# A change to a kernel

A Trainium2 kernel in raw Bass. Each change is traced through the code before it is run; then its result is given, and at the end why.

## The inputs

From the reference program:

~~~python
D_MODEL = 1024
BATCH = 1
SEQ = 256
DEPTH = 2
DEC_BATCH = 8
DEC_SEQ = 8
PAST_LEN = 2048
PAGE_SIZE = 128
GLA_HEADS = 4
GLA_DK = 64
GLA_DV = 128
GLA_RANK = 16
GLA_TAU = 16.0
GLA_CHUNK = 64
SB_HEADS = 4
SB_DIM = 64
SB_BLOCK = 128
SB_BIAS_INIT = -8.0
CONV_CH = 256
CONV_WIDTH = 31
D_FF = 2816
EPS = 1e-6
GLA_QK = GLA_HEADS * GLA_DK
GLA_V = GLA_HEADS * GLA_DV
SB_W = SB_HEADS * SB_DIM
MIX_WIDTH = GLA_V + SB_W + CONV_CH
IN_SIZES = (GLA_QK, GLA_QK, GLA_V, GLA_V, GLA_RANK, SB_W, SB_W, SB_W, 2 * CONV_CH)
IN_COLS = sum(IN_SIZES)
kernel_name = "hymba_gla_stickbreak_conformer_macaron_step"
_drawn_inputs = setup_inputs
def setup_inputs(seed: int = 0) -> dict:
    key = jax.random.key(seed)
    keys = jax.random.split(key, 32)
    f32 = jnp.float32
    nrm = lambda i, shape, scale: jax.random.normal(keys[i], shape, f32) * scale
    gain = lambda i, shape: 1.0 + 0.02 * jax.random.normal(keys[i], shape, f32)
    n_pages = PAST_LEN // PAGE_SIZE
    n_used = DEC_BATCH * n_pages
    n_pool = n_used + (n_used + 3) // 4
    page_table = jax.random.permutation(keys[4], n_pool)[:n_used].reshape(DEC_BATCH, n_pages).astype(jnp.int32)
    L, D, F = DEPTH, D_MODEL, D_FF
    return {
        'x_prompt': nrm(0, (BATCH, SEQ, D), 1.0),
        'x_sample': nrm(1, (DEC_BATCH, DEC_SEQ, D), 1.0),
        'cache_sb_k': nrm(2, (L, n_pool, PAGE_SIZE, SB_HEADS, SB_DIM), 1.0),
        'cache_sb_v': nrm(3, (L, n_pool, PAGE_SIZE, SB_HEADS, SB_DIM), 1.0),
        'page_table': page_table,
        'state_gla': nrm(5, (L, DEC_BATCH, GLA_HEADS, GLA_DK, GLA_DV), 1.0),
        'state_conv': nrm(6, (L, DEC_BATCH, CONV_WIDTH - 1, CONV_CH), 0.5),
        'ffn1_norm_pre': gain(7, (L, D)),
        'ffn1_norm_post': gain(8, (L, D)),
        'ffn1_w_gate': nrm(9, (L, D, F), D ** -0.5),
        'ffn1_w_up': nrm(10, (L, D, F), D ** -0.5),
        'ffn1_w_down': nrm(11, (L, F, D), F ** -0.5),
        'mix_norm_pre': gain(12, (L, D)),
        'mix_norm_post': gain(13, (L, D)),
        'w_in': nrm(14, (L, D, IN_COLS), D ** -0.5),
        'gla_w_a2': nrm(15, (L, GLA_RANK, GLA_QK), GLA_RANK ** -0.5),
        'gla_b_a': nrm(16, (L, GLA_QK), 0.1),
        'gla_norm': gain(17, (L, GLA_V)),
        'sb_bias': SB_BIAS_INIT + nrm(28, (L, SB_HEADS), 0.1),
        'conv_w': nrm(18, (L, CONV_WIDTH, CONV_CH), CONV_WIDTH ** -0.5),
        'conv_b': nrm(19, (L, CONV_CH), 0.02),
        'conv_norm_g': gain(20, (L, CONV_CH)),
        'conv_norm_b': nrm(21, (L, CONV_CH), 0.02),
        'w_out': nrm(22, (L, MIX_WIDTH, D), MIX_WIDTH ** -0.5),
        'ffn2_norm_pre': gain(23, (L, D)),
        'ffn2_norm_post': gain(24, (L, D)),
        'ffn2_w_gate': nrm(25, (L, D, F), D ** -0.5),
        'ffn2_w_up': nrm(26, (L, D, F), D ** -0.5),
        'ffn2_w_down': nrm(27, (L, F, D), F ** -0.5),
    }
def setup_inputs(seed=0):
    import zlib
    import numpy as np
    out = dict(_drawn_inputs(seed))
    spreads = {}
    factors = {'ffn1_norm_post': 2.881,
     'gla_norm': 14.361,
     'sb_bias': 8.0,
     'conv_norm_g': 16.857,
     'conv_norm_b': 16.859,
     'ffn2_norm_pre': 3.912,
     'ffn2_norm_post': 16.243,
     'mix_norm_post': 3.111}
    for name, (base, spread) in spreads.items():
        noise = np.random.default_rng([zlib.crc32(name.encode()), seed]).standard_normal(out[name].shape)
        drawn = base * np.exp(spread * noise) if base else spread * noise
        out[name] = __import__('jax').numpy.asarray(drawn.astype(out[name].dtype))
    for name, factor in factors.items():
        out[name] = (out[name] * factor).astype(out[name].dtype)
    return out
~~~

## The kernel

This version passes the check below. Parts that the changes do not touch are left out, as marked.

~~~python
from contextlib import ExitStack, contextmanager
import numpy as np
import concourse.bass as bass
from concourse import mybir
ALU = mybir.AluOpType
ACT = mybir.ActivationFunctionType
F32 = mybir.dt.float32
F32R = mybir.dt.float32r
U8 = mybir.dt.uint8
I32 = mybir.dt.int32
P = 128
D = 1024
# ... lines 13 to 16 left out
TP = 256
DB, DT = 8, 8
TS = DB * DT
# ... lines 20 to 25 stand in the diff
DV = 128
TAPS = 31
HALO = TAPS - 1
EXT = HALO + TP + DB * (HALO + DT)
EPS = 1e-6
NEG = -1e30
# ... lines 32 to 42 left out
NIN = len(UNITS_IN)
U_FFN = 2 * FT + 3 * KD
U_IN = U_FFN
U_OUT = U_IN + NIN
U_FFN2 = U_OUT + KD
U_END = U_FFN2 + U_FFN
PAR = {}
# ... lines 50 to 56 left out
def constants():
    i = np.arange(P)
    parts, at, n = [], {}, 0
    def put(name, a):
        nonlocal n
        full = np.zeros((P, a.shape[1]), np.float32)
        full[:a.shape[0]] = a
        at[name] = (n, n + a.shape[1])
        n += a.shape[1]
        parts.append(full)
# ... lines 67 to 71 left out
    put("from_here", (i[:, None] >= i[None, :]).astype(np.float32))
    seg = np.ones(T)
# ... lines 74 to 86 stand in the diff
    level[:, 0] = np.eye(P)
    for n_, w in enumerate(LEVELS):
# ... lines 89 to 95 left out
sq_ready sq_used r_ready h_ready h_hi h_lo x_ready gate_act gate_up gu_hi gu_lo f_ready fsq_ready ss_done post_mean
zin_act zin_dve qb_clear cst_turned cst_placed out_turned out_placed_act out_placed_dve
# ... lines 98 to 107 stand in the diff
        self.eng, self.own, self.count, self.last = eng, own, {}, None
        self.per, self.turn = {}, 0
    def __call__(self, ins, sem=None):
        sem = self.own if sem is None else sem
        ins.then_inc(sem, 1)
        self.count[sem.name] = self.count.get(sem.name, 0) + 1
        self.last = (sem, self.count[sem.name])
        return ins
    def settle(self):
        sem, n = self.last
        per = self.per.get(sem.name, 0)
        self.eng.wait_ge(sem, self.turn * per + n if per else n)
    @contextmanager
    def repeat(self, start, stop, per):
        before = dict(self.count)
        self.per = {s.name: k for s, k in per}
        with self.eng.Fori(start, stop) as i:
            self.turn = i - start
            yield i
        for name, n in self.count.items():
            if n != before.get(name, 0):
                assert n - before.get(name, 0) == self.per.get(name), (name, n, before.get(name), self.per.get(name))
                self.count[name] = before.get(name, 0) + self.per[name] * (stop - start)
        self.last = (self.last[0], self.count[self.last[0].name])
        self.per, self.turn = {}, 0
def build(nc, ins, outs):
    stack = ExitStack()
    top = [nc.sbuf_base + 31 & ~31]
    def sb(name, shape, dt=F32, at=None):
        size = int(np.prod(shape[1:])) * (1 if dt == U8 else 4)
        size = size + 31 & ~31
        where = top[0] if at is None else at[0]
        if at is None:
            top[0] += size
        else:
            at[0] += size
        return nc.alloc_sbuf_tensor_at(name, shape, dt, offset=where)
# ... lines 145 to 150 left out
    level = sb("level", [P, 8, P], U8)
    xT = sb("xT", [P, KD, T])
# ... lines 153 to 160 stand in the diff
    rs = sb("rs", [P, T])
    rln = sb("rln", [P, T])
    ht = sb("ht", [P, 2, T])
    parn = sb("parn", [P, P])
    par = sb("par", [P, NPAR])
    sbb = sb("sbb", [P, H])
    wa2 = sb("wa2", [16, 256])
    pages = sb("pages", [1, DB * PAGES], I32)
# ... lines 169 to 174 left out
    end_ffn = a[0]
    a = [base]
    qs = sb("qs", [P, 2, T], at=a)
    ks = sb("ks", [P, 2, T], at=a)
# ... lines 179 to 190 stand in the diff
    gk = sb("gk", [P, 2, T], at=a)
    gv = sb("gv", [P, NT, 512], at=a)
# ... lines 193 to 209 left out
    end_a = a[0]
    a = [both]
# ... lines 212 to 230 stand in the diff
    def cst_(name, rows=P, cols=None):
        lo, hi = AT[name]
        return const[0:rows, lo:hi if cols is None else lo + cols]
    bank = [stack.enter_context(nc.psum_tensor(f"bank{i}", [P, 512], F32)) for i in range(8)]
# ... lines 235 to 241 stand in the diff
            sp_.dma_start(const[:, :], ins["const"]).then_inc(sm["const_loaded"], 16)
            sp_.dma_start(level_in[:, :], ins["level"]).then_inc(sm["const_loaded"], 16)
            sp_.dma_start(pages[:, :], ins["page_table"].rearrange("(o b) n -> o (b n)", o=1)).then_inc(sm["const_loaded"], 16)
            sp_.dma_start(xn[:, 0:2, :], ins["x_prompt"].rearrange("o (n p) d -> p (o n) d", p=P)).then_inc(sm["x_loaded"], 16)
            sp_.dma_start(xn[0:TS, 2, :], ins["x_sample"].rearrange("b t d -> (b t) d")).then_inc(sm["x_loaded"], 16)
# ... lines 247 to 272 left out
    with nc.Fori(0, L) as layer:
        one = bass.ds(layer, 1)
# ... lines 275 to 280 stand in the diff
                def load(u, src, n, static=True, first=False):
                    slot = (u if isinstance(u, int) else u[0]) % SLOTS
                    if isinstance(u, int):
                        if u >= SLOTS:
                            sp_.wait_ge(sm["w_lo"], u - SLOTS + 1)
                    else:
                        sp_.wait_ge(sm["w_lo"], u[1] + (u[0] - SLOTS + 1))
                    sp_.dma_start(raw[:, slot, 0:n, :], src).then_inc(w_loaded[slot], 16)
                def cols(w, k0, n, c):
                    src = w[one, k0 * P:(k0 + n) * P, c if isinstance(c, bass.DynSlice) else slice(c, c + P)]
# ... lines 291 to 307 left out
                ffn(0, ins["ffn1_w_gate"], ins["ffn1_w_up"], ins["ffn1_w_down"])
                for m, (_, _, c) in enumerate(UNITS_IN):
# ... lines 310 to 337 stand in the diff
            @block.gpsimd
            def _(pool):
# ... lines 340 to 357 left out
                so = sm["state_out"]
                for name, t in (("k", skn), ("v", svn)):
                    pool.dma_start(outs["prompt_sb_" + name][one].rearrange("l o (n p) h d -> p (l o n) (h d)", p=P), t[:, 0:2, :]).then_inc(so, 16)
                    pool.dma_start(outs["sample_sb_" + name][one].rearrange("l b t h d -> (l b t) (h d)"), t[0:TS, 2, :]).then_inc(so, 16)
                pool.dma_start(outs["prompt_conv_state"][one].rearrange("l o k c -> (l o k) c"), cso[0:HALO, 2, :]).then_inc(so, 16)
                for g in range(2):
                    pool.dma_start(outs["sample_conv_state"][one, 4 * g:4 * g + 4].rearrange("l b k c -> (l b k) c"), cso[0:4 * HALO, g, :]).then_inc(so, 16)
                pool.wait_ge(sm["st_done"], 16)
                for p_ in range(2):
# ... lines 367 to 375 stand in the diff
                def product(out, pairs, width=T, m=P):
                    last = None
# ... lines 378 to 515 left out
                for b in range(DB):
                    for h in range(H):
                        r, p_ = head(h)
                        c0 = (b % 2) * 256 + p_ * DV
# ... lines 520 to 522 left out
                for h in range(H):
# ... lines 524 to 536 left out
                    for b in range(DB):
                        c0 = TP + DT * b
# ... lines 539 to 541 left out
                for h in range(H):
                    pe.wait_ge(sm["o_sq"], h + 1)
                    pe.matmul(bank[h][:, 0:T], cst_("mean_dv"), osq[:, h, :], start=True, stop=True).then_inc(sm["o_mean"], 1)
# ... lines 545 to 549 left out
                pe.wait_ge(sm["conv_v"], 2)
# ... lines 551 to 559 stand in the diff
                    pe.matmul(bank[2 * (h % 2)][:, p_ * P:(p_ + 1) * P], ks[r, p_, P:TP], qs[r, p_, P:TP], start=True, stop=True)
                    last = pe.matmul(bank[2 * (h % 2) + 1][:, p_ * TP:(p_ + 1) * TP], ks[r, p_, 0:P], qs[r, p_, 0:TP], start=True, stop=True)
                last.then_inc(sm["pz_prod"], 1)
                pe.wait_ge(sm["pz_sp"], 1)
# ... lines 564 to 566 left out
                for p_ in range(2):
                    o = bank[5 + p_][:, :].rearrange("p (h t) -> p h t", h=2)[:, :, P:TP]
# ... lines 569 to 577 stand in the diff
                    c0 = p_ * TP
                    pe.matmul(bank[7][r, c0:c0 + TP], svn[:, 0, h * DK:(h + 1) * DK],
                              ps_z[:, 1 + p_, (h % 2) * TP:(h % 2 + 1) * TP], start=True, stop=False, skip_group_check=True)
# ... lines 581 to 635 stand in the diff
                    unit(U_OUT + n, bank[4 + n % 2][:, 0:T], hh, hl, KD, first_wait=sm["mix_lo"] if n == 0 else None)
# ... lines 637 to 639 left out
            def _(act):
                A = Steps(act, sm["act_step"])
# ... lines 642 to 677 left out
                def evac_f(c, n, u, i=None, unguarded=False):
                    add = 0 if i is None else 4 * i
# ... lines 680 to 685 left out
                    src = fT[:, n, :] if i is None else fT[:, bass.ds(i * 4 + n, 1), :].rearrange("p a t -> p (a t)")
# ... lines 687 to 691 left out
                def ffn(k, U0):
                    c = 2 * k
                    pre_norm(c)
                    def pair(i, u, n, peeled):
                        for t in range(2):
                            c0, v = u(2 * t)
# ... lines 698 to 705 left out
                            dst = guh[:, t, :] if peeled else guh[:, bass.ds(i * 2 + t, 1), :].rearrange("p a t -> p (a t)")
# ... lines 707 to 728 left out
                for g in range(2):
                    for c in range(2):
                        dst = ext[:, c, HALO + TP:].rearrange("p (b t) -> p b t", b=DB)[:, 4 * g:4 * g + 4, 0:HALO]
# ... lines 732 to 748 left out
                act.wait_ge(sm["qb_clear"], 1)
# ... lines 750 to 757 stand in the diff
                exp_ln()
# ... lines 759 to 797 left out
                act.wait_ge(sm["zn_neg"], 1)
                A(nsa(tn[:, :, :], tn[:, :, :], ACT.Exp))
                A.settle()
                A(nsa(tn[:, :, :], tn[:, :, :], ACT.Ln, bias=1.0), sm["zn_l"])
                act.wait_ge(sm["pz_lw"], 3)
# ... lines 803 to 833 stand in the diff
                    A(nsa(hh[:, j, 0:T], fT[:, j, :], ACT.Copy), sm["mix_hi"])
                act.wait_ge(sm["mix_lo"], KD)
# ... lines 836 to 841 left out
            def _(dve):
                V = Steps(dve, sm["dve_step"])
# ... lines 844 to 877 left out
                        V(dve.scalar_tensor_tensor(ht[:, j % 2, :], fT[:, j, :], par[:, g0 + j:g0 + j + 1], rs[:, :], ALU.mult, ALU.mult), sm["dve_step"])
# ... lines 879 to 885 left out
                def ffn(k, U0):
# ... lines 887 to 889 left out
                    def pair(i, u, peeled):
                        for t in range(2):
# ... lines 892 to 894 left out
                            c0, v = u(2 * t + 1)
# ... lines 896 to 928 left out
                dve.wait_ge(sm["w_used"], U_IN)
# ... lines 930 to 936 stand in the diff
                def conv(k):
                    V.settle()
                    for c in range(2):
                        w = par[:, PAR["conv_w"] + 2 * k + c:PAR["conv_w"] + 2 * k + c + 1]
                        bias = par[:, PAR["conv_b"] + c:PAR["conv_b"] + c + 1]
# ... lines 942 to 1012 left out
                def place(n_):
                    for i, n in enumerate(level_tiles(n_)):
# ... lines 1015 to 1017 left out
                        for h2 in range(2):
                            scores = bank[2 * ((used[n_] + i) % 3) + h2][0:rows, 0:2 * P].rearrange("p (h t) -> p h t", h=2)
# ... lines 1020 to 1046 left out
                for b in range(DB):
                    for p_ in range(2):
                        c0 = (b % 2) * 256 + p_ * DV
# ... lines 1050 to 1064 left out
                for h in range(H):
                    bias = sbb[:, h:h + 1]
                    V(dve.scalar_tensor_tensor(ps_z[:, 0, h * P:(h + 1) * P], bank[2 * (h % 2)][:, h // 2 * P:(h // 2 + 1) * P], bias, cst_("causal"), ALU.add, ALU.add))
                    c0 = (h % 2) * TP
                    o, i = ps_z[:, 1 + h // 2, c0:c0 + TP], bank[2 * (h % 2) + 1][:, h // 2 * TP:(h // 2 + 1) * TP]
                    V(dve.scalar_tensor_tensor(o[:, 0:P], i[:, 0:P], bias, cst_("causal"), ALU.add, ALU.add))
                    V(dve.tensor_scalar(o[:, P:TP], i[:, P:TP], bias, None, ALU.add))
# ... lines 1072 to 1131 stand in the diff
                for j in range(KD):
                    dve.wait_ge(sm["mix_hi"], j + 1)
                    V(dve.tensor_tensor(hl[:, j, 0:T], fT[:, j, :], hh[:, j, 0:T].bitcast(F32), ALU.subtract), sm["mix_lo"])
# ... lines 1135 to 1141 left out
    with nc.Block() as block:
# ... lines 1143 to 1156 left out
                    dve.tensor_copy(xn[0:rows, n, g * 512:(g + 1) * 512], bank[2 * n + g][0:rows, :]).then_inc(sm["y_placed"], 1)
        @block.sync
        def _(sp_):
# ... lines 1160 to 1162 left out
            sp_.wait_ge(sm["y_placed"], 6)
            sp_.dma_start(outs["y_sample"].rearrange("b t d -> (b t) d"), xn[0:TS, 2, :]).then_inc(sm["x_stored"], 16)
            sp_.wait_ge(sm["x_stored"], 48)
    stack.close()
O_BANK = (6, 7, 4, 5)
KT_SEM = ("kt_act", "kt_dve")
def head(h):
# ... lines 1170 to 1191 stand in the diff
        "ffn2_norm_post", "ffn2_w_gate", "ffn2_w_up", "ffn2_w_down"]
_OUTS = [("y_prompt", (1, TP, D)), ("y_sample", (DB, DT, D)), ("prompt_sb_k", (L, 1, TP, H, DK)),
# ... lines 1194 to 1197 left out
def kernel(**inputs):
# ... lines 1199 to 1203 left out
    ins = {name[3:]: nc.dram_tensor(name, a.shape, mybir.dt.from_np(a.dtype), kind="ExternalInput").ap()
# ... lines 1205 to 1209 left out
~~~

## The check

Each version is built for the chip and then run in the instruction-level simulator with its race detector on. The run must end, and the outputs must be finite and agree with the reference within bounds. A version can fail by a data race, a semaphore race, a deadlock, NaN or inf, wrong values, a read of memory that it has not written, or a refusal by the build. The simulator fills memory that was never written with NaN and refuses most reads of bytes that still belong to an earlier tile.

## Change 1, to the kernel above

~~~diff
--- before.py
+++ after.py
@@ -20,6 +20,7 @@
 T = TP + TS
 TPAD = 384
 NT = 3
+G = 4
 PAGES = 16
 H = 4
 DK = 64
@@ -74,13 +75,12 @@
     seg[[0, P]] = 0
     seg[TP::DT] = 0
     put("gla_keep", np.tile(seg, (P, 1)))
-    page = np.ones((32, PAGES))
-    page[:, PAGES - 1] = 0
-    put("page_keep", np.tile(page.reshape(-1), (P, 1)))
     put("causal", np.where(i[:, None] < i[None, :], 0, NEG))
     b, t = i[:TS] // DT, i[:TS] % DT
-    cb, ct = i // 16, i % 8
-    put("new_mask", np.where((b[:, None] == cb[None, :]) & (t[:, None] < ct[None, :]), 0, NEG))
+    qbatch, qhead, qt_ = i // 32, i // DT % H, i % DT
+    mask = [np.where((b[None, :] == G * g + qbatch[:, None]) & (t[None, :] < qt_[:, None]), 0, NEG) for g in range(DB // G)]
+    put("new_mask", np.concatenate(mask, 1))
+    put("head_of", (qhead[:, None] == np.arange(H)[None, :]).astype(np.float32))
     put("batch_of", (b[:, None] == np.arange(DB)[None, :]).astype(np.float32))
     put("eps", np.full((P, 1), EPS))
     level = np.zeros((P, 8, P), np.int32)
@@ -98,10 +98,11 @@
 loga_pre loga_x loga_neg loga_l b_ready qk_d qk_e qk_ready qk_used att_done khat_d khat_e khat_ready
 knat_turned knat_ready knm_ready s1_prod st_prod s1_ready s2_ready st_done o_prod o_sq o_mean o_r o_done
 conv_packed conv_y conv_mean conv_d conv_v conv_var conv_r conv_n conv_done
-qb_ready pz_prod pz_neg pz_l pz_sp pz_cum pz_lw pz_w po_prod po_done
-zn_prod zn_neg zn_l zn_sp zn_cum zn_lw wn_ready sn_ready
-k_loaded0 k_loaded1 v_loaded0 v_loaded1 kt_turned kt_act kt_dve kt_used z_prod z_placed z_neg z_l sf_ready cum_prod
-lw_ready w_ready o_ready so_done mix_hi mix_lo y_turned y_placed
+qb_ready pz_prod pz_neg pz_l pz_sp pz_cum pz_lw pz_w po_done
+zn_prod zn_neg zn_l zn_lw wn_ready
+zn_s wn_turned wn_placed
+k_loaded0 k_loaded1 v_loaded kt_turned kt_act kt_dve kt_used z_placed z_l lw_ready w_ready wt_turned wt_placed v_used
+po_prod oq_placed oq_turned so_done mix_hi mix_lo y_turned y_placed
 """
 class Steps:
     def __init__(self, eng, own):
@@ -153,8 +154,10 @@
     raw = sb("raw", [P, SLOTS, 8, P])
     w_h = sb("w_h", [P, SLOTS, 8, P], F32R)
     w_l = sb("w_l", [P, SLOTS, 8, P], F32R)
+    h_at = top[0]
     hh = sb("hh", [P, KD, TPAD], F32R)
     hl = sb("hl", [P, KD, TPAD], F32R)
+    h_end = top[0]
     fT = sb("fT", [P, KD, T])
     sq = sb("sq", [P, 2, T])
     ss = sb("ss", [P, T])
@@ -179,12 +182,12 @@
     svn = sb("svn", [P, NT, 256], at=a)
     yT = sb("yT", [P, 2, T], at=a)
     ext = sb("ext", [P, 2, EXT], at=a)
-    qb = sb("qb", [P, 2, DB * 16], at=a)
-    b32 = sb("b32", [P, 2, 16], at=a)
-    zn = sb("zn", [TS, 2, DB * 16], at=a)
-    tn = sb("tn", [TS, 2, DB * 16], at=a)
-    spn = sb("spn", [TS, 2, DB * 16], at=a)
-    sn = sb("sn", [P, 2, DB, 16], at=a)
+    qb = sb("qb", [P, 2, DB * 32], at=a)
+    bq = sb("bq", [P, 1], at=a)
+    zn = sb("zn", [P, DB // G, TS], at=a)
+    tn = sb("tn", [P, DB // G, TS], at=a)
+    sn = sb("sn", [P, DB // G, TS], at=a)
+    wTn = sb("wTn", [P, DB // G, P], at=a)
     both = a[0]
     gate = sb("gate", [P, 4, T], at=a)
     gq = sb("gq", [P, 2, T], at=a)
@@ -212,19 +215,19 @@
     ps_z = sb("ps_z", [P, 3, 512], at=a)
     ps_t = sb("ps_t", [P, 3, 512], at=a)
     ps_s = sb("ps_s", [P, 3, 512], at=a)
-    pz_end = a[0]
-    a = [both]
-    kpg = sb("kpg", [P, 2, 8, 256], at=a)
-    vpg = sb("vpg", [P, 2, PAGES, 256], at=a)
-    kT = sb("kT", [P, 2, 512], at=a)
-    z_ = sb("z_", [P, 512], at=a)
-    t_ = sb("t_", [P, 512], at=a)
-    zs = sb("zs", [P, 2, 512], at=a)
-    sp = sb("sp", [P, 2, 512], at=a)
-    sf = sb("sf", [P, 2, 512], at=a)
-    ww = sb("ww", [P, 2, PAGES, 32], at=a)
+    vpg = sb("vpg", [P, 2, G, 4, 256], at=a)
+    kT = sb("kT", [P, 2, G, 2, 256], at=a)
+    z_ = sb("z_", [P, 2, 512], at=a)
+    t_ = sb("t_", [P, 2, 512], at=a)
+    s_ = sb("s_", [P, 2, 512], at=a)
+    oq = ht[:, 0, 0:256]
     end_s = a[0]
-    nc_end = max(end_ffn, end_a, end_s, pz_end)
+    a = [h_at]
+    kpg = sb("kpg", [P, 2, G, 2, 256], at=a)
+    w_ = sb("w_", [P, 2, 512], at=a)
+    wT = sb("wT", [P, 2, 4, P], at=a)
+    assert a[0] <= h_end
+    nc_end = max(end_ffn, end_a, end_s)
     assert nc_end <= nc.sbuf_usable_end, (nc_end, nc.sbuf_usable_end, end_ffn, end_a, end_s)
     xn = nc.alloc_sbuf_tensor_at("xn", [P, NT, D], F32, offset=base)
     level_in = nc.alloc_sbuf_tensor_at("level_in", [P, 8 * P], I32, offset=base + NT * D * 4)
@@ -235,7 +238,6 @@
     sm = {name: sem(name) for name in SEMAPHORES.split()}
     w_loaded = [sm[f"w_loaded{s}"] for s in range(SLOTS)]
     k_loaded = [sm["k_loaded0"], sm["k_loaded1"]]
-    v_loaded = [sm["v_loaded0"], sm["v_loaded1"]]
     with nc.Block() as block:
         @block.sync
         def _(sp_):
@@ -275,6 +277,12 @@
         def lay(ap, pattern, **kw):
             letters = pattern.split("->")
             return ap[one].rearrange("l " + letters[0] + "->" + letters[1].replace("*", "l"), **kw)
+        def load_page(eng, dst, cache, it, b, n, loaded, free=None):
+            at = (it // (PAGES // 4) * G + b) * PAGES + first_page(it) + n
+            idx = eng.value_load(pages[0:1, at:at + 1], min_val=0, max_val=cache.shape[1] - 1)
+            if free is not None:
+                eng.wait_ge(*free)
+            eng.dma_start(dst.rearrange("p (h d) -> p h d", h=H), cache[one, bass.ds(idx, 1)].rearrange("l n p h d -> p (l n h) d")).then_inc(loaded, 16)
         with nc.Block() as block:
             @block.sync
             def _(sp_):
@@ -310,28 +318,13 @@
                     load(U_IN + m, cols(ins["w_in"], 0, KD, c), KD)
                 for n in range(LEAD):
                     load(U_OUT + n, cols(ins["w_out"], 0, KD, n * P), KD)
-                def page(dst, cache, b, n, s, free=None):
-                    idx = sp_.value_load(pages[0:1, bass.ds(b * PAGES + n, 1)], min_val=0,
-                                         max_val=ins["cache_sb_k"].shape[1] - 1)
-                    if free is not None:
-                        sp_.wait_ge(*free)
-                    sp_.dma_start(dst, cache[one, bass.ds(idx, 1)].rearrange("l n p h d -> p (l n h) d")).then_inc(s, 16)
-                def batch(b, par_, k_free=True, v_free=True):
-                    for half in range(2):
-                        for n in range(8):
-                            page(kpg[:, half, n, :].rearrange("p (h d) -> p h d", h=H), ins["cache_sb_k"], b, 8 * half + n,
-                                 k_loaded[half], (sm["kt_turned"], b * 8 + (4 * half - 4)) if k_free and n == 0 else None)
-                    for n in range(PAGES):
-                        page(vpg[:, par_, n, :].rearrange("p (h d) -> p h d", h=H), ins["cache_sb_v"], b, n,
-                             v_loaded[par_], (sm["o_ready"], b - 1) if v_free and n == 0 else None)
-                sp_.wait_ge(sm["pz_w"], 1)
-                sp_.wait_ge(sm["po_prod"], 1)
-                sp_.wait_ge(sm["state_out"], 16 * 10)
-                batch(0, 0, False, False)
-                batch(1, 1, True, False)
-                with sp_.Fori(1, DB // 2) as i:
-                    for p_ in range(2):
-                        batch(i * 2 + p_, p_)
+                sp_.wait_ge(sm["w_used"], U_OUT)
+                for it in range(ITS):
+                    for s_i in range(2):
+                        for b in range(G):
+                            for j in range(2):
+                                load_page(sp_, kpg[:, s_i, b, j, :], ins["cache_sb_k"], it, b, 2 * s_i + j, k_loaded[s_i],
+                                          (sm["kt_turned"], 8 * it - 4 + 4 * s_i) if it and b == j == 0 else None)
                 for n in range(LEAD, KD):
                     load(U_OUT + n, cols(ins["w_out"], 0, KD, n * P), KD)
                 ffn(U_FFN2, ins["ffn2_w_gate"], ins["ffn2_w_up"], ins["ffn2_w_down"])
@@ -367,9 +360,17 @@
                     pool.dma_start(outs["sample_gla_state"][one, :, 2 * p_:2 * p_ + 2].rearrange("l b h k v -> (h k) (l b) v"), st[:, :, p_, :]).then_inc(so, 16)
                 pool.wait_ge(sm["s2_ready"], 2)
                 pool.dma_start(outs["prompt_gla_state"][one].rearrange("l o (p h) k v -> (h k) (l o p) v", p=2), s2[:, :, :]).then_inc(so, 16)
+                pool.wait_ge(so, 16 * 10)
+                pool.wait_ge(sm["pz_w"], 1)
+                pool.wait_ge(sm["po_prod"], 1)
+                for it in range(ITS):
+                    for b in range(G):
+                        for n in range(4):
+                            load_page(pool, vpg[:, it % 2, b, n, :], ins["cache_sb_v"], it, b, n, sm["v_loaded"],
+                                      (sm["v_used"], it - 1) if it >= 2 and b == n == 0 else None)
                 pool.wait_ge(sm["par_loaded"], 16 * 14)
                 pool.wait_ge(sm["state_loaded"], 16 * 4)
-                pool.wait_ge(so, 16 * 10)
+                pool.wait_ge(sm["v_loaded"], 256 * ITS)
                 pool.dma_reset()
             @block.tensor
             def _(pe):
@@ -551,9 +552,13 @@
                 for c in range(2):
                     last = pe.matmul(bank[5][:, 0:T], cst_("mean_ch"), sq[:, c, :], start=(c == 0), stop=(c == 1))
                 last.then_inc(sm["conv_var"], 1)
-                pe.wait_ge(sm["qb_ready"], 2)
-                for p_ in range(2):
-                    last = pe.matmul(bank[0][0:TS, TP + p_ * P:TP + (p_ + 1) * P], ks[:, p_, TP:T], qb[:, p_, :], start=True, stop=True)
+                pe.wait_ge(sm["qb_ready"], 4)
+                for g in range(DB // G):
+                    for p_ in range(2):
+                        for b in range(G):
+                            c0 = (G * g + b) * 32
+                            last = pe.matmul(bank[0][32 * b:32 * b + 32, TP + g * TS:TP + (g + 1) * TS], qb[:, p_, c0:c0 + 32],
+                                             ks[:, p_, TP:T], start=(p_ == 0), stop=(p_ == 1), skip_group_check=True)
                 last.then_inc(sm["zn_prod"], 1)
                 for h in range(H):
                     r, p_ = head(h)
@@ -569,9 +574,6 @@
                     later = ps_s[:, 0, 2 * P * p_:2 * P * (p_ + 1)].rearrange("p (h t) -> p h t", h=2)
                     last = pe.matmul(o, cst_("ones"), later, start=False, stop=True, skip_group_check=True)
                 last.then_inc(sm["pz_cum"], 1)
-                pe.wait_ge(sm["zn_sp"], 1)
-                pe.matmul(bank[2][0:TS, 256:512], cst_("from_here", TS, TS), spn[:, :, :], start=True, stop=True)
-                pe.matmul(bank[0][:, 0:256], cst_("ones", TS), spn[:, :, :], start=True, stop=True).then_inc(sm["zn_cum"], 1)
                 pe.wait_ge(sm["pz_w"], 1)
                 for h in range(H):
                     r, p_ = head(h)
@@ -581,55 +583,77 @@
                     last = pe.matmul(bank[7][r, c0 + P:c0 + TP], svn[:, 1, h * DK:(h + 1) * DK],
                                      ps_z[:, 0, h * P:(h + 1) * P], start=False, stop=True, skip_group_check=True)
                 last.then_inc(sm["po_prod"], 1)
+                pe.wait_ge(sm["wn_ready"], 1)
+                for g in range(DB // G):
+                    last = pe.transpose(bank[3][0:TS, g * P:(g + 1) * P], zn[:, g, :], cst_("ident"))
+                last.then_inc(sm["wn_turned"], 1)
                 pe.wait_ge(sm["po_done"], 1)
-                pe.wait_ge(sm["sn_ready"], 1)
-                pe.wait_ge(sm["wn_ready"], 1)
-                def stage_a(b, p_):
-                    late = not (isinstance(b, int) and b == 0)
-                    def chunk(n):
-                        half = n // 4
-                        if n % 4 == 0:
-                            pe.wait_ge(k_loaded[half], b * P + P)
-                        if late or n >= 2:
-                            pe.wait_ge(sm[KT_SEM[n % 2]], b * 4 + n // 2)
-                        for j in range(4):
-                            last = pe.transpose(bank[n % 2][:, j * P:(j + 1) * P],
-                                                kpg[:, half, 2 * (n % 4) + j // 2, (j % 2) * P:(j % 2 + 1) * P], cst_("ident"))
+                pe.wait_ge(sm["wn_placed"], 1)
+                def turn_keys(st_i):
+                    pe.wait_ge(k_loaded[st_i % 2], P * (st_i // 2 + 1))
+                    for b in range(G):
+                        if st_i:
+                            pe.wait_ge(sm[KT_SEM[b % 2]], 2 * st_i - 1 + b // 2)
+                        for p_ in range(2):
+                            for j in range(2):
+                                last = pe.transpose(bank[b][:, p_ * 256 + j * P:p_ * 256 + (j + 1) * P],
+                                                    kpg[:, st_i % 2, b, j, p_ * P:(p_ + 1) * P], cst_("ident"))
                         last.then_inc(sm["kt_turned"], 1)
-                    def score(n):
-                        pe.wait_ge(sm[KT_SEM[n % 2]], b * 4 + n // 2 + 1)
-                        if n == 0 and not (isinstance(b, int) and b < 2):
-                            pe.wait_ge(sm["z_placed"], b - 1)
-                        for j in range(4):
-                            n_, pr = 2 * n + j // 2, j % 2
-                            last = pe.matmul(bank[2 + p_][:, n_ * 32 + pr * 16:n_ * 32 + pr * 16 + 16],
-                                             kT[:, n % 2, j * P:(j + 1) * P], qb[:, pr, of_batch(b)], start=True, stop=True)
-                        last.then_inc(sm["kt_used"], 1)
-                    chunk(0)
-                    for n in range(1, 8):
-                        chunk(n)
-                        score(n - 1)
-                    score(7)
-                def stage_b(b, p_):
-                    pe.wait_ge(sm["sf_ready"], b + 1)
-                    if not (isinstance(b, int) and b < 2):
-                        pe.wait_ge(sm["lw_ready"], b - 1)
-                    pe.matmul(bank[4 + p_][:, :], cst_("from_here"), sp[:, p_, :], start=True, stop=False, skip_group_check=True)
-                    o = bank[4 + p_][:, :].rearrange("p (c n) -> p c n", n=PAGES)[:, :, 0:PAGES - 1]
-                    later = sf[:, p_, :].rearrange("p (c n) -> p c n", n=PAGES)[:, :, 1:PAGES]
-                    pe.matmul(o, cst_("ones"), later, start=False, stop=True, skip_group_check=True).then_inc(sm["cum_prod"], 1)
-                def stage_c(b, p_):
-                    pe.wait_ge(sm["w_ready"], b + 1)
-                    pe.wait_ge(v_loaded[p_], (b - p_) * P + 2 * P)
-                    pe.wait_ge(sm["so_done"], b * 2)
-                    for pr in range(2):
-                        o = bank[6 + p_][:, pr * 16:pr * 16 + 16]
-                        for n in range(PAGES):
-                            pe.matmul(o, vpg[:, p_, n, pr * P:(pr + 1) * P], ww[:, p_, n, pr * 16:pr * 16 + 16], start=(n == 0), stop=False)
-                        last = pe.matmul(o, svn[0:TS, 2, pr * P:(pr + 1) * P], zn[:, pr, of_batch(b)], start=False, stop=True)
-                    last.then_inc(sm["o_ready"], 1)
-                pipeline(pe.Fori, stage_a, stage_b, stage_c)
-                pe.wait_ge(sm["so_done"], 2 * DB)
+                def scores(st_i):
+                    it = st_i // 2
+                    for k_ in KT_SEM:
+                        pe.wait_ge(sm[k_], 2 * st_i + 2)
+                    if st_i % 2 == 0 and it >= 2:
+                        pe.wait_ge(sm["z_placed"], it - 1)
+                    for p_ in range(2):
+                        for b in range(G):
+                            c0 = (it // (PAGES // 4) * G + b) * 32
+                            last = pe.matmul(bank[4 + it % 2][32 * b:32 * b + 32, st_i % 2 * 256:(st_i % 2 + 1) * 256],
+                                             qb[:, p_, c0:c0 + 32], kT[:, st_i % 2, b, p_, :],
+                                             start=(p_ == 0), stop=(p_ == 1), skip_group_check=True)
+                    last.then_inc(sm["kt_used"], 1)
+                def keys(it):
+                    turn_keys(2 * it)
+                    if it:
+                        scores(2 * it - 1)
+                    turn_keys(2 * it + 1)
+                    scores(2 * it)
+                def new_values(g):
+                    if g:
+                        pe.wait_ge(sm["so_done"], 4 * g)
+                    pe.matmul(bank[7][:, 0:256], wTn[:, g, :], svn[:, 2, :], start=True, stop=False, skip_group_check=True)
+                def values(it):
+                    pe.wait_ge(sm["w_ready"], it + 1)
+                    if it:
+                        pe.wait_ge(sm["wt_placed"], it)
+                    for j in range(4):
+                        last = pe.transpose(bank[6][:, j * P:(j + 1) * P], w_[:, it % 2, j * P:(j + 1) * P], cst_("ident"))
+                    last.then_inc(sm["wt_turned"], 1)
+                    pe.wait_ge(sm["wt_placed"], it + 1)
+                    pe.wait_ge(sm["v_loaded"], 256 * (it + 1))
+                    for j in range(4):
+                        for b in range(G):
+                            last = pe.matmul(bank[7][32 * b:32 * b + 32, 0:256], wT[:, it % 2, j, 32 * b:32 * b + 32],
+                                             vpg[:, it % 2, b, j, :], start=False, stop=(j == 3 and it % 4 == 3), skip_group_check=True)
+                    last.then_inc(sm["v_used"], 1)
+                def outputs(g):
+                    pe.wait_ge(sm["oq_placed"], g + 1)
+                    for p_ in range(2):
+                        last = pe.transpose(bank[7][:, 256 + p_ * P:256 + (p_ + 1) * P], oq[:, p_ * P:(p_ + 1) * P], cst_("ident"))
+                    last.then_inc(sm["oq_turned"], 1)
+                new_values(0)
+                for it in range(ITS):
+                    keys(it)
+                    if it == ITS - 1:
+                        scores(2 * it + 1)
+                    if it:
+                        values(it - 1)
+                    if it == 4:
+                        outputs(0)
+                        new_values(1)
+                values(ITS - 1)
+                outputs(1)
+                pe.wait_ge(sm["so_done"], 8)
                 for n in range(KD):
                     if n >= 2:
                         pe.wait_ge(sm["f_ready"], 8 + n - 1)
@@ -750,8 +774,9 @@
                 A.settle()
                 for h2 in range(2):
                     r = slice(h2 * DK, (h2 + 1) * DK)
-                    dst = qb[r, :, :].rearrange("p a (b g q) -> p a b g q", g=2, q=DT)[:, :, :, h2, :]
-                    A(nsa(dst, qs[r, :, TP:T].rearrange("p a (b q) -> p a b q", q=DT), ACT.Copy), sm["qb_ready"])
+                    for p_ in range(2):
+                        dst = qb[r, p_, :].rearrange("p (b h q) -> p b h q", h=H, q=DT)[:, :, 2 * p_ + h2, :]
+                        A(nsa(dst, qs[r, p_, TP:T].rearrange("p (b q) -> p b q", q=DT), ACT.Copy), sm["qb_ready"])
                 act.wait_ge(sm["out_turned"], 2)
                 A(nsa(skn[:, 0:2, :], bank[0][:, :].rearrange("p (n c) -> p n c", n=2), ACT.Copy), sm["out_placed_act"])
                 A(nsa(skn[0:TS, 2, :], bank[1][0:TS, 0:256], ACT.Copy), sm["out_placed_act"])
@@ -803,31 +828,43 @@
                 A(nsa(ps_z[:, :, :], ps_z[:, :, :], ACT.Exp), sm["pz_w"])
                 act.wait_ge(sm["zn_lw"], 1)
                 A(nsa(zn[:, :, :], zn[:, :, :], ACT.Exp), sm["wn_ready"])
+                act.wait_ge(sm["wn_turned"], 1)
+                A(nsa(wTn[0:TS, :, :].rearrange("p g c -> p (g c)"), bank[3][0:TS, 0:256], ACT.Copy), sm["wn_placed"])
                 act.wait_ge(sm["po_prod"], 1)
                 A(nsa(fT[:, 4:6, 0:TP], bank[7][:, :].rearrange("p (a t) -> p a t", a=2), ACT.Copy), sm["po_done"])
                 act.wait_ge(sm["conv_n"], 2)
                 for c in range(2):
                     A(nsa(fT[:, 6 + c, :], yT[:, c, :], ACT.Silu, bias=par[:, PAR["conv_norm_b"] + c:PAR["conv_norm_b"] + c + 1]), sm["conv_done"])
                 exp_ln()
-                def stage_a(b, p_):
-                    for n in range(0, 8, 2):
-                        act.wait_ge(sm["kt_turned"], b * 8 + n + 1)
-                        if not (isinstance(b, int) and b == 0 and n < 2):
-                            act.wait_ge(sm["kt_used"], b * 8 + n - 1)
-                        A(nsa(kT[:, 0, :], bank[0][:, :], ACT.Copy), sm["kt_act"])
-                    act.wait_ge(sm["z_neg"], b + 1)
-                    A(nsa(t_[:, :], t_[:, :], ACT.Exp))
+                def keys(it):
+                    for st_i in (2 * it, 2 * it + 1):
+                        for b in (0, 2):
+                            act.wait_ge(sm["kt_turned"], 4 * st_i + b + 1)
+                            if st_i >= 2:
+                                act.wait_ge(sm["kt_used"], st_i - 1)
+                            A(nsa(kT[:, st_i % 2, b].rearrange("p a c -> p (a c)"), bank[b][:, :], ACT.Copy), sm["kt_act"])
+                def softplus(it):
+                    t = t_[:, it % 2, :]
+                    act.wait_ge(sm["z_placed"], it + 1)
+                    if it >= 2:
+                        act.wait_ge(sm["lw_ready"], it - 1)
+                    A(nsa(t, z_[:, it % 2, :], ACT.Abs))
                     A.settle()
-                    A(nsa(t_[:, :], t_[:, :], ACT.Ln, bias=1.0), sm["z_l"])
-                def stage_b(b, p_):
-                    act.wait_ge(sm["lw_ready"], b + 1)
-                    if not (isinstance(b, int) and b < 2):
-                        act.wait_ge(sm["o_ready"], b - 1)
-                    A(nsa(ww[:, p_].rearrange("p n c -> p c n"), zs[:, p_, :].rearrange("p (c n) -> p c n", n=PAGES), ACT.Exp), sm["w_ready"])
-                def loop(start, stop):
-                    return A.repeat(start, stop, [(sm["kt_act"], 8), (sm["z_l"], 2), (sm["w_ready"], 2), (sm["act_step"], 2)])
-                pipeline(loop, stage_a, stage_b, lambda b, p_: None)
-                act.wait_ge(sm["so_done"], 2 * DB)
+                    A(nsa(t, t, ACT.Exp, scale=-1.0))
+                    A.settle()
+                    A(nsa(t, t, ACT.Ln, bias=1.0), sm["z_l"])
+                def weights(it):
+                    act.wait_ge(sm["lw_ready"], it + 1)
+                    if it >= 2:
+                        act.wait_ge(sm["wt_turned"], it - 1)
+                    A(nsa(w_[:, it % 2, :], z_[:, it % 2, :], ACT.Exp), sm["w_ready"])
+                for it in range(ITS):
+                    keys(it)
+                    if it:
+                        weights(it - 1)
+                    softplus(it)
+                weights(ITS - 1)
+                act.wait_ge(sm["so_done"], 8)
                 act.wait_ge(sm["o_done"], 4)
                 A.settle()
                 for j in range(KD):
@@ -930,7 +967,7 @@
                 V(dve.memset(qb[:, :, :], 0.0), sm["qb_clear"])
                 for c in range(2):
                     V(dve.memset(ext[:, c, 0:HALO], 0.0))
-                V(dve.tensor_copy(b32[:, :, :].rearrange("p a (g q) -> p (a g) q", q=DT), sbb[:, :].unsqueeze(2).to_broadcast([P, H, DT])))
+                V(dve.memset(wTn[:, :, :], 0.0))
                 V(dve.memset(att[:, :, :, :], 0.0))
                 V(dve.memset(qt[:, :, :, :], 0.0))
                 V(dve.memset(kt[:, :, :, :], 0.0))
@@ -1072,60 +1109,77 @@
                 V.settle()
                 V(dve.scalar_tensor_tensor(ps_t[:, :, :], ps_z[:, :, :], -1.0, ps_z[:, :, :], ALU.mult, ALU.min), sm["pz_neg"])
                 dve.wait_ge(sm["zn_prod"], 1)
-                V(dve.tensor_tensor(zn[:, :, :].rearrange("p a (b c) -> p a b c", c=16),
-                                    bank[0][0:TS, 256:512].rearrange("p (a b c) -> p a b c", a=2, c=16),
-                                    b32[0:TS, :, :].unsqueeze(2).to_broadcast([TS, 2, DB, 16]), ALU.add))
+                V(dve.tensor_tensor(tn[:, 0, 0:H], cst_("head_of"), sbb[:, :], ALU.mult))
                 V.settle()
-                V(dve.tensor_tensor(zn[:, :, :], zn[:, :, :], cst_("new_mask", TS).unsqueeze(1).to_broadcast([TS, 2, P]), ALU.add))
+                V(dve.tensor_reduce(bq[:, :], tn[:, 0, 0:H], mybir.AxisListType.X, ALU.add))
+                V.settle()
+                V(dve.scalar_tensor_tensor(zn[:, :, :].rearrange("p g c -> p (g c)"), bank[0][:, TP:TP + 2 * TS], bq[:, :], cst_("new_mask"), ALU.add, ALU.add))
                 V.settle()
                 V(dve.scalar_tensor_tensor(tn[:, :, :], zn[:, :, :], -1.0, zn[:, :, :], ALU.mult, ALU.min), sm["zn_neg"])
                 dve.wait_ge(sm["pz_l"], 1)
                 V(dve.scalar_tensor_tensor(ps_s[:, :, :], ps_z[:, :, :], 0.0, ps_t[:, :, :], ALU.max, ALU.add), sm["pz_sp"])
                 dve.wait_ge(sm["zn_l"], 1)
-                V(dve.scalar_tensor_tensor(spn[:, :, :], zn[:, :, :], 0.0, tn[:, :, :], ALU.max, ALU.add), sm["zn_sp"])
+                V(dve.scalar_tensor_tensor(tn[:, :, :], zn[:, :, :], 0.0, tn[:, :, :], ALU.max, ALU.add))
+                V.settle()
+                for g in range(DB // G):
+                    V(dve.tensor_tensor_scan(sn[:, g, ::-1], cst_("ones", cols=TS), tn[:, g, ::-1], 0.0, ALU.mult, ALU.add))
+                V.settle()
+                V(dve.tensor_tensor(zn[:, :, :], zn[:, :, :], sn[:, :, :], ALU.subtract), sm["zn_lw"])
                 dve.wait_ge(sm["pz_cum"], 1)
                 for n in range(3):
                     V(dve.tensor_tensor(ps_z[:, n, :], ps_z[:, n, :], bank[4 + n][:, :], ALU.subtract), sm["pz_lw"])
-                dve.wait_ge(sm["zn_cum"], 1)
-                V(dve.tensor_tensor(zn[:, :, :].rearrange("p a c -> p (a c)"), zn[:, :, :].rearrange("p a c -> p (a c)"), bank[2][0:TS, 256:512], ALU.subtract), sm["zn_lw"])
-                V(dve.tensor_copy(sn[:, :, :, :].rearrange("p a b c -> p (a b c)"), bank[0][:, 0:256]), sm["sn_ready"])
                 dve.wait_ge(sm["pz_w"], 1)
                 dve.wait_ge(sm["po_prod"], 1)
-                def stage_a(b, p_):
-                    for n in range(1, 8, 2):
-                        dve.wait_ge(sm["kt_turned"], b * 8 + n + 1)
-                        if not (isinstance(b, int) and b == 0 and n < 2):
-                            dve.wait_ge(sm["kt_used"], b * 8 + n - 1)
-                        V(dve.tensor_copy(kT[:, 1, :], bank[1][:, :]), sm["kt_dve"])
-                    dve.wait_ge(sm["kt_used"], b * 8 + 8)
-                    V(dve.tensor_tensor(z_[:, :].rearrange("p (c n) -> p c n", n=PAGES),
-                                        bank[2 + p_][:, :].rearrange("p (n c) -> p c n", n=PAGES),
-                                        b32[:, :, :].rearrange("p a c -> p (a c)").unsqueeze(2).to_broadcast([P, 32, PAGES]), ALU.add), sm["z_placed"])
+                def keys(it):
+                    for st_i in (2 * it, 2 * it + 1):
+                        for b in (1, 3):
+                            dve.wait_ge(sm["kt_turned"], 4 * st_i + b + 1)
+                            if st_i >= 2:
+                                dve.wait_ge(sm["kt_used"], st_i - 1)
+                            V(dve.tensor_copy(kT[:, st_i % 2, b].rearrange("p a c -> p (a c)"), bank[b][:, :]), sm["kt_dve"])
+                def place_scores(it):
+                    dve.wait_ge(sm["kt_used"], 2 * it + 2)
+                    if it >= 2:
+                        dve.wait_ge(sm["w_ready"], it - 1)
+                    V(dve.tensor_scalar(z_[:, it % 2, :], bank[4 + it % 2][:, :], bq[:, :], None, ALU.add), sm["z_placed"])
+                def log_weights(it):
+                    z, t, s = z_[:, it % 2, :], t_[:, it % 2, :], s_[:, it % 2, :]
+                    dve.wait_ge(sm["z_l"], it + 1)
+                    V(dve.scalar_tensor_tensor(t, z, 0.0, t, ALU.max, ALU.add))
                     V.settle()
-                    V(dve.scalar_tensor_tensor(t_[:, :], z_[:, :], -1.0, z_[:, :], ALU.mult, ALU.min), sm["z_neg"])
-                    if not (isinstance(b, int) and b < 2):
-                        dve.wait_ge(sm["w_ready"], b - 1)
-                    s_ = sn[:, :, of_one(b), :].rearrange("p a b c -> p (a b) c") if not isinstance(b, int) else sn[:, :, b, :]
-                    V(dve.tensor_tensor(zs[:, p_, :].rearrange("p (a c n) -> p a c n", a=2, n=PAGES),
-                                        z_[:, :].rearrange("p (a c n) -> p a c n", a=2, n=PAGES),
-                                        s_.unsqueeze(3).to_broadcast([P, 2, 16, PAGES]), ALU.subtract))
-                    dve.wait_ge(sm["z_l"], b + 1)
-                    V(dve.scalar_tensor_tensor(sp[:, p_, :], z_[:, :], 0.0, t_[:, :], ALU.max, ALU.add))
+                    later = sn[:, it // 4, 0:1] if it % 4 == 0 else s_[:, 1 - it % 2, 0:1]
+                    V(dve.tensor_tensor_scan(s[:, ::-1], cst_("ones", cols=1).to_broadcast([P, 512]), t[:, ::-1], later, ALU.mult, ALU.add))
                     V.settle()
-                    V(dve.tensor_tensor_scan(sf[:, p_, ::-1], cst_("page_keep")[:, ::-1], sp[:, p_, ::-1], 0.0, ALU.mult, ALU.add), sm["sf_ready"])
-                def stage_b(b, p_):
-                    dve.wait_ge(sm["cum_prod"], b + 1)
-                    V(dve.tensor_tensor(zs[:, p_, :], zs[:, p_, :], bank[4 + p_][:, :], ALU.subtract), sm["lw_ready"])
-                def stage_c(b, p_):
-                    dve.wait_ge(sm["o_ready"], b + 1)
-                    for h2 in range(2):
-                        r = slice(h2 * DK, (h2 + 1) * DK)
-                        at = bass.ds(b * DT + TP, DT) if not isinstance(b, int) else slice(TP + DT * b, TP + DT * b + DT)
-                        V(dve.tensor_copy(fT[r, 4:6, at], bank[6 + p_][r, 0:32].rearrange("p (a g q) -> p a g q", a=2, g=2)[:, :, h2, :]), sm["so_done"])
-                def loop(start, stop):
-                    return V.repeat(start, stop, [(sm["kt_dve"], 8), (sm["z_placed"], 2), (sm["z_neg"], 2), (sm["dve_step"], 4),
-                                                  (sm["sf_ready"], 2), (sm["lw_ready"], 2), (sm["so_done"], 4)])
-                pipeline(loop, stage_a, stage_b, stage_c)
+                    V(dve.tensor_tensor(z, z, s, ALU.subtract), sm["lw_ready"])
+                def weights(it):
+                    dve.wait_ge(sm["wt_turned"], it + 1)
+                    if it >= 2:
+                        dve.wait_ge(sm["v_used"], it - 1)
+                    V(dve.tensor_copy(wT[:, it % 2].rearrange("p n c -> p (n c)"), bank[6][:, :]), sm["wt_placed"])
+                def outputs(g):
+                    dve.wait_ge(sm["v_used"], 4 * g + 4)
+                    if g:
+                        dve.wait_ge(sm["oq_turned"], g)
+                    V(dve.tensor_copy(oq[:, :], bank[7][:, 0:256]), sm["oq_placed"])
+                    dve.wait_ge(sm["oq_turned"], g + 1)
+                    for p_ in range(2):
+                        for h2 in range(2):
+                            r = slice(h2 * DK, (h2 + 1) * DK)
+                            c0 = TP + 32 * g
+                            src = bank[7][r, 256 + p_ * P:256 + (p_ + 1) * P].rearrange("p (b h q) -> p b h q", h=H, q=DT)[:, :, 2 * p_ + h2, :]
+                            V(dve.tensor_copy(fT[r, 4 + p_, c0:c0 + 32].rearrange("p (b q) -> p b q", q=DT), src), sm["so_done"])
+                for it in range(ITS):
+                    keys(it)
+                    if it:
+                        weights(it - 1)
+                    if it == 4:
+                        outputs(0)
+                    place_scores(it)
+                    log_weights(it)
+                weights(ITS - 1)
+                outputs(1)
+                V(dve.memset(hh[:, :, T:].bitcast(I32), 0))
+                V(dve.memset(hl[:, :, T:].bitcast(I32), 0))
                 dve.wait_ge(sm["conv_done"], 2)
                 dve.wait_ge(sm["po_done"], 1)
                 V.settle()
@@ -1170,22 +1224,9 @@
     return slice((h % 2) * DK, (h % 2 + 1) * DK), h // 2
 def level_tiles(n_):
     return range(NT if n_ <= 3 else 2)
-def of_batch(b):
-    return slice(b * 16, b * 16 + 16) if isinstance(b, int) else bass.ds(b * 16, 16)
-def of_one(b):
-    return bass.ds(b, 1)
-def pipeline(loop, stage_a, stage_b, stage_c):
-    stage_a(0, 0)
-    stage_a(1, 1)
-    stage_b(0, 0)
-    with loop(1, DB // 2) as i:
-        for p_ in range(2):
-            stage_a(i * 2 + p_, p_)
-            stage_b(i * 2 + (p_ - 1), 1 - p_)
-            stage_c(i * 2 + (p_ - 2), p_)
-    stage_b(DB - 1, 1)
-    stage_c(DB - 2, 0)
-    stage_c(DB - 1, 1)
+ITS = DB // G * (PAGES // 4)
+def first_page(it):
+    return PAGES - 4 - it % (PAGES // 4) * 4
 _INS = ["x_prompt", "x_sample", "cache_sb_k", "cache_sb_v", "page_table", "state_gla", "state_conv", "ffn1_norm_pre",
         "ffn1_norm_post", "ffn1_w_gate", "ffn1_w_up", "ffn1_w_down", "mix_norm_pre", "mix_norm_post", "w_in", "gla_w_a2",
         "gla_b_a", "gla_norm", "sb_bias", "conv_w", "conv_b", "conv_norm_g", "conv_norm_b", "w_out", "ffn2_norm_pre",
~~~

### Trace

1. The hunks, in order.
- Constants: `G = 4`; `page_keep` (512 columns) is dropped; `new_mask` becomes [128,128] by query row; `head_of` [128,4] is new.
- Semaphores: `v_loaded0 v_loaded1` become one `v_loaded`; new are `wn_turned`, `wn_placed`, `wt_turned`, `wt_placed`, `v_used`, `oq_placed`, `oq_turned`.
- SBUF: `h_at..h_end` spans `hh`,`hl` and now also holds `kpg`,`w_`,`wT`; `qb` doubles; `bq`,`wTn` are new; `vpg`,`kT`,`z_`,`t_`,`s_` follow `ps_s`; `oq` lies in `ht`.
- SP: K pages only, 8 unrolled iterations. Pool: V pages on its own queue.
- PE: sample scores with queries stationary, banks 0-3 turned keys, 4-5 scores, 6 turned weights, 7 outputs.
- ACT and DVE: matching copies, softplus, a scan across 512 keys with carry, output placement, `hh`/`hl` pad memsets.
- Helpers: `pipeline` goes; `ITS = 8`, `first_page`.

2. Query layout. `qb` columns are `b*32 + h*8 + q`; ACT writes half `h2` at head `2*p_+h2`, four increments, and PE waits `qb_ready` 4. The masks use `i // 32`, `i // DT % H`, `i % DT`, the same order. `bq` comes from `head_of * sbb` reduced over four columns, with settles between. This closes.

3. Zero regions. In the new-key scores, `start=(p_ == 0)` for row block b clears bank 0 in quadrant b; `p_ = 1` finishes before the next g starts. In `scores`, stage 1's start clears bits of stage 0's half, whose sum is already complete. Bank 7: `new_values(0)` starts, sixteen value matmuls per iteration add with `start=False`, and the `outputs` transposes follow `values(3)`. `new_values(1)` waits `so_done` 4. Does a transpose break an open group? None is open then; this closes.

4. Key handshakes. Stage 0: four `kt_turned` increments, ACT copies b = 0,2 and DVE b = 1,3, so each `KT_SEM` reaches 2 and `scores(0)` waits 2. Stage 8 at b = 0 waits `kt_act` 15, the stage-7 copy of bank 0. Stage 15 ends with `kt_act` 32, awaited by `scores(15)`. `kT` slot reuse waits `kt_used >= st_i - 1`, which is `scores(st_i-2)`. K reload at it = 1, s_i = 0 waits `kt_turned` 4, stage 0. At the last, it = 7, s_i = 1, it waits 56, stage 13. All agree.

5. Possible deadlock around it = 3 and 4. DVE `place_scores(3)` waits `kt_used` 8, from `scores(7)`, which PE issues in `keys(4)` after `turn_keys(8)`. Of the copies, that needs only stage 7's, done in `keys(3)` before DVE stalls. PE reaches there after `values(2)`, which needs ACT `weights(2)` and DVE `weights(2)`, both ahead of their iteration-3 stalls. `outputs(0)` on DVE follows `weights(3)`; its `v_used` 4 comes from `values(3)` ahead of PE `outputs(0)`. No cycle.

6. Softplus and scan. `t = ln(1 + exp(-|z|))`, then `max(z,0)+t`; reversed scan gives an inclusive suffix sum; iteration 0 takes pages 12-15 and carry `sn[:,0,0:1]`, iteration 4 takes `sn[:,1,0:1]`, others `s_[:,1-it%2,0:1]`. Subtracting gives the log weight. Slot reuse: `z_` waits `w_ready` it-1, `t_` waits `lw_ready` it-1, and `s_` stays on DVE with settles. Closed.

7. `hh` aliases. `kpg` 16384 + `w_` 4096 + `wT` 4096 = 24576 bytes; `hh`+`hl` = 2·8·384·4 = 24576, so the assert holds. SP waits `w_used >= U_OUT` before overwriting. The pads T:384 are zeroed after `outputs(1)`, and `V.settle()` precedes the `mix_lo` increments that PE awaits.

8. `new_values` reads `svn[:, 2, :]` on all 128 rows; formerly only `0:TS`. `wTn` rows 64-127 are zeroed, but NaN there would spoil the sum. `svn` starts at base+5120, so its third slot is base+7168 to 8192, inside `xn[:,1,768:1024]`, which the prompt load writes on all partitions. Finite values times zero give zero, but a read as `svn` of bytes that still belong to `xn` would be refused. Whether `svn` itself or other buffers write there later stands in omitted lines.

9. Removed SP waits. Formerly `state_out` 160 stood before the K loads and hence before ACT and DVE wrote `kT`. Now Pool waits on it, for `vpg`. Could `kT` or `z_`, at `both`+51200 onward, overlap a state DMA source? The offsets of `st`, `s2`, `cso` are left out, so this stays open.

10. `v_loaded`. Pool issues sixteen DMAs per iteration, each `.then_inc(loaded, 16)`, so 256 per iteration. The free wait is `(sm["v_used"], it - 1) if it >= 2`, so iterations 0 and 1 are issued with no wait between them: 32 DMAs, up to 512 increments, on one semaphore. PE waits `256 * (it + 1)`: 256 for iteration 0. Is 256 reachable only by iteration 0's DMAs? The Trainium skill's DMA page says each DMA's sixteen engines finish independently and post +1 each, and that with two DMAs in flight on one semaphore such a wait can pass before the earlier one has landed; it asks for one semaphore per in-flight slot. Fifteen complete DMAs of iteration 0 and one of iteration 1 give the same 256.

11. Does another wait order the two groups? At it = 2 Pool waits `v_used` 1, after `values(0)`; iteration 1 may still be in flight then, so 512 can also be met by iteration 2. Only the last wait, 2048, is exact. The same Pool queue does not help, since that page says DMAs through one queue are not ordered in completion. K differs: `k_loaded[s_i]` is per slot, and its reload waits until PE has consumed the previous load (step 4). The removed code had `v_loaded[p_]` per slot, with the reload behind `o_ready`; that protection is gone.

12. Other checks. Page indices: at it = 7, b = 3, n = 3 the index is (4+3)·16 + 0 + 3 = 115, under 128. `oq` reuse waits `oq_turned`. `wT` reuse waits `v_used` it-1. Column tiles at 0/32/64/96 are legal by the Trainium skill's TensorE page. The space total cannot be formed from the printed lines.

13. Weighing. The certain structural fault is in steps 10 and 11: the wait on `v_loaded` can be met by increments of different in-flight DMAs, with a read of unlanded `vpg` as its consequence. The possible overlap of step 9 ranks below, as its addresses are not printed. The forecast is a semaphore race on `v_loaded`; the doubt is whether the detector treats one Pool queue as ordered.

Verdict before the run: it fails with a semaphore race (chance of passing: 30 in 100).

### Result

The version failed with a semaphore race.

~~~text
SemaphoreRace: PE (I-7219) waits for semaphore $197 v_loaded >= 256, which can be met by Pool (I-3045) (incremented it to 16), Pool (I-3061) (incremented it to 32), Pool (I-3077) (incremented it to 48), Pool (I-3093) (incremented it to 64), Pool (I-3109) (incremented it to 80), Pool (I-3125) (incremented it to 96), Pool (I-3141) (incremented it to 112), Pool (I-3157) (incremented it to 128), Pool (I-3173) (incremented it to 144), Pool (I-3189) (incremented it to 160), Pool (I-3205) (incremented it to 176), Pool (I-3221) (incremented it to 192), Pool (I-3237) (incremented it to 208), Pool (I-3253) (incremented it to 224), Pool (I-3269) (incremented it to 240), Pool (I-3285) (incremented it to 256) and also by Pool (I-3285) (incremented it to 256), Pool (I-3301) (incremented it to 272), Pool (I-3317) (incremented it to 288), Pool (I-3333) (incremented it to 304), Pool (I-3349) (incremented
~~~

## Trying a fix

Steps 10 and 11 found it: PE (I-7219) waits for v_loaded >= 256, and beside iteration 0's sixteen Pool DMAs (I-3045 to I-3285), iteration 1's, from I-3301, can supply the count. The message is cut after I-3349. A repair needs one semaphore per vpg slot.

~~~diff
--- before.py
+++ after.py
@@ -102,5 +102,5 @@
 zn_prod zn_neg zn_l zn_lw wn_ready
 zn_s wn_turned wn_placed
-k_loaded0 k_loaded1 v_loaded kt_turned kt_act kt_dve kt_used z_placed z_l lw_ready w_ready wt_turned wt_placed v_used
+k_loaded0 k_loaded1 v_loaded0 v_loaded1 kt_turned kt_act kt_dve kt_used z_placed z_l lw_ready w_ready wt_turned wt_placed v_used
 po_prod oq_placed oq_turned so_done mix_hi mix_lo y_turned y_placed
 """
@@ -239,4 +239,5 @@
     w_loaded = [sm[f"w_loaded{s}"] for s in range(SLOTS)]
     k_loaded = [sm["k_loaded0"], sm["k_loaded1"]]
+    v_loaded = [sm["v_loaded0"], sm["v_loaded1"]]
     with nc.Block() as block:
         @block.sync
@@ -367,9 +368,10 @@
                     for b in range(G):
                         for n in range(4):
-                            load_page(pool, vpg[:, it % 2, b, n, :], ins["cache_sb_v"], it, b, n, sm["v_loaded"],
+                            load_page(pool, vpg[:, it % 2, b, n, :], ins["cache_sb_v"], it, b, n, v_loaded[it % 2],
                                       (sm["v_used"], it - 1) if it >= 2 and b == n == 0 else None)
                 pool.wait_ge(sm["par_loaded"], 16 * 14)
                 pool.wait_ge(sm["state_loaded"], 16 * 4)
-                pool.wait_ge(sm["v_loaded"], 256 * ITS)
+                for loaded in v_loaded:
+                    pool.wait_ge(loaded, 128 * ITS)
                 pool.dma_reset()
             @block.tensor
@@ -631,5 +633,5 @@
                     last.then_inc(sm["wt_turned"], 1)
                     pe.wait_ge(sm["wt_placed"], it + 1)
-                    pe.wait_ge(sm["v_loaded"], 256 * (it + 1))
+                    pe.wait_ge(v_loaded[it % 2], 256 * (it // 2 + 1))
                     for j in range(4):
                         for b in range(G):
~~~

Each slot's semaphore gains 256 per load. The next load into that slot waits for v_used it-1, raised only after PE's wait for the previous load, so no later increment can meet that wait. Both end at 1024, which Pool awaits before dma_reset. One more semaphore is needed. The remaining doubt is a fault hidden by the first: kT and z_ may overlap sources of the state DMAs, whose offsets are left out. Chance of passing: 77 in 100.

The patched version passed the check.

The run confirms that one semaphore per `vpg` slot removes the race, and that no further fault stops the check; the patched version was not run on a chip. The patch cures the fault. It gives up only the merged `v_loaded`: the Pool queue, the V reload gate and two V iterations in flight stay. The forecast's doubt about left-out offsets did not show. The try's sentence that a repair needs one semaphore per `vpg` slot is too strict: a Pool wait for `v_loaded` >= `256 * it` before each later iteration's loads would also order the increments, but would give up two V iterations in flight. `k_loaded` is already per slot and needs no mend.

## Why change 1 failed

The rule comes from the Trainium skill's DMA page: two DMA groups in flight must not share a semaphore whose wait stands for the first. The original kernel kept them apart with `v_loaded[p_]`, with the reload behind `o_ready`.

A chip is exposed to harm as well: the same page reports stale partitions on trn2 from such sharing, gone once each buffer had its own semaphore.

The trace in hindsight. Steps 10 and 11 decided it, and they hold.

Step 1's list of new semaphores omits `zn_s`, which no printed line uses. Steps 4 and 12 recount correctly in `kt_turned` 56 and page index 115, and step 7 in 24576 bytes.

Steps 8 and 9 leaned on left-out lines. The patched version keeps the full `svn[:, 2, :]` read and leaves the SP waits of step 9 removed, and it passes, which settles both doubts for the simulator only. The doubt in step 13 about one Pool queue is settled for this wait: the detector does not take the queue's increments of `v_loaded` as ordered. The space total that step 12 could not form is settled too, since both versions built.

To carry over. When DMAs into different slots share one semaphore, look at each wait, not only the first, for increments that it does not mean to count: if one is ordered neither after the wait nor after the increments that the wait counts, the wait does not show that its own slot has landed.
